# A change to a kernel

A Trainium2 kernel in raw Bass. Each change is traced through the code before it is run; then its result is given, and at the end why.

## The inputs

From the reference program:

~~~python
D_MODEL = 2048
BATCH = 1
SEQ = 256
DEPTH = 1
D_MIX = D_MODEL
D_SSM = D_MIX // 2
D_ATTN = D_MIX - D_SSM
HEAD_DIM = 64
N_HEADS = D_ATTN // HEAD_DIM
SSM_GROUP = 16
N_SSM_GROUPS = D_SSM // SSM_GROUP
SSM_STATE = 64
DILATIONS = ((128, 1), (512, 4), (2048, 16))
D_FF = ((8 * D_MODEL // 3 + 127) // 128) * 128
DT_MIN = 0.001
DT_MAX = 0.1
EPS = 1e-6
NEG_INF = -1e30
_first_inputs = first_inputs
_narrow_inputs = first_inputs
GRID_W = 64
CTX_LEN = 256
NH_A = 8
DK_A = 128
DV_A = 256
QK_A = NH_A * DK_A
V_A = NH_A * DV_A
CONV_W = 3
CHUNK = 64
M_INIT = -1e30
NH_B = 16
NKV_B = 4
HD_B = 128
Q_B = NH_B * HD_B
KV_B = NKV_B * HD_B
ROT_HALF = HD_B // 2
ROPE_THETA = 10000.0
Q_BLOCK = 128
ALPHA = (2 * DEPTH) ** 0.25
BETA = (8 * DEPTH) ** -0.25
KV_WIDTHS = (2 * QK_A, V_A, 4 * NH_A, KV_B, KV_B)
N_KV = 2 * QK_A + V_A + 4 * NH_A + 2 * KV_B
OUT_WIDTHS = (V_A, V_A, Q_B, Q_B, 2 * D_MODEL)
N_IN = N_KV + 2 * V_A + 2 * Q_B + 2 * D_MODEL
_drawn_inputs = setup_inputs
def setup_inputs(seed=0):
    out = dict(first_inputs(seed))
    for name, value in second_inputs(seed + 1).items():
        if name != "x":
            out[name + "_2"] = value
    return out
def setup_inputs(seed=0):
    import zlib
    import numpy as np
    out = dict(_drawn_inputs(seed))
    spreads = {}
    factors = {}
    for name, (base, spread) in spreads.items():
        noise = np.random.default_rng([zlib.crc32(name.encode()), seed]).standard_normal(out[name].shape)
        drawn = base * np.exp(spread * noise) if base else spread * noise
        out[name] = __import__('jax').numpy.asarray(drawn.astype(out[name].dtype))
    for name, factor in factors.items():
        out[name] = (out[name] * factor).astype(out[name].dtype)
    return out
~~~

## The kernel

This version passes the check below. Parts that the changes do not touch are left out, as marked.

~~~python
from contextlib import ExitStack
import numpy as np
import concourse.bass as bass
from concourse import mybir
F32 = mybir.dt.float32
F32R = mybir.dt.float32r
ALU = mybir.AluOpType
ACT = mybir.ActivationFunctionType
X_AXIS = mybir.AxisListType.X
P = 128
SEQ = 256
D = 2048
KT = D // P
D_FF = 5504
FT = D_FF // P
BLK = 512
# ... lines 17 to 22 left out
EPS = 1e-6
SLOTS = 4
LEAD = 4
BIG_NEG = -1e30
TWO_PI = 6.283185307179586
NH_A, DK_A, DV_A = 8, 128, 256
VA = DV_A + 1
NH_B, NKV_B, HD_B = 16, 4, 128
# ... lines 31 to 48 left out
AT = plan()
TOTAL_CHUNKS = AT["end"][0]
class Steps:
    def __init__(self, eng, sem):
        self.eng, self.sem, self.n = eng, sem, 0
    def did(self, ins):
        self.n += 1
        ins.then_inc(self.sem, 1)
        return self.n
    def settle(self):
        self.eng.wait_ge(self.sem, self.n)
def build(nc, A, out):
    ctx = ExitStack()
    with ctx:
        def sem(name):
            return ctx.enter_context(nc.semaphore(name))
        top = [16512]
        def at(name, shape, dt=F32, offset=None):
            size = 4 * int(np.prod(shape[1:]))
            if offset is None:
                offset = top[0]
                top[0] += -(-size // 32) * 32
            assert offset + size <= 229344, (name, offset, size)
            return nc.alloc_sbuf_tensor_at(name, shape, dt, offset=offset)
        class Region:
            def __init__(self, offset):
                self.o = offset
            def __call__(self, name, shape, dt=F32):
                t = at(name, shape, dt, offset=self.o)
                self.o += -(-4 * int(np.prod(shape[1:])) // 32) * 32
                return t
        resid = at("resid", [P, 2, D])
        act_hi = at("act_hi", [P, KT, SEQ], F32R)
        act_lo = at("act_lo", [P, KT, SEQ], F32R)
# ... lines 83 to 88 left out
        ident = at("ident_sb", [P, P])
        gains = at("gains_sb", [P, 4, KT])
        stat = at("stat", [P, 64])
        stage0_dscale = top[0]
        dscale = at("dscale", [P, 2, P])
        dscale_att = at("dscale_att", [P, 2, P])
        row_stats = at("row_stats", [P, 2, 4, 6])
        token_norm = at("token_norm", [P, 16])
        row_mv = token_norm[:, 0:4].rearrange("p (h v) -> p h v", h=2)
        norm_mean, norm_root, rstd, row_sq = (token_norm[:, 4 + 2 * n:6 + 2 * n] for n in range(4))
        c_pairs = at("c_pairs", [P, KT + 15, 2])
        pick = at("pick", [P, 2, 2])
        b_mod_col = at("b_mod_col", [P, 3 * KT])
        mod_col = at("mod_col", [P, 3 * KT, 2])
        eye32 = at("eye32", [P, 32])
        stage0 = top[0]
        r = Region(stage0)
        g_hi = r("g_hi", [P, FT, SEQ], F32R)
        g_lo = r("g_lo", [P, FT, SEQ], F32R)
        silu_gate = r("silu_gate", [P, 2, BLK])
# ... lines 109 to 114 stand in the diff
        w_raw_ready = [sem(f"w_raw_ready{s}") for s in range(SLOTS)]
        w_hi_done, w_lo_done, w_used = sem("w_hi_done"), sem("w_lo_done"), sem("w_used")
        fetched = [sem("fetched_a"), sem("fetched_b")]
        consts_ready = sem("consts_ready")
        x_ready = [sem(f"x_ready{q}") for q in range(4)]
        tt_turned, tt_hi, tt_lo, pst_evac = sem("tt_turned"), sem("tt_hi"), sem("tt_lo"), sem("pst_evac")
        cn_mean, cn_root, cn_rstd = sem("cn_mean"), sem("cn_root"), sem("cn_rstd")
# ... lines 122 to 129 left out
        cx_loaded, cx_ready, cx_turned, cx_hi, cx_lo = (
            sem("cx_" + n) for n in ("loaded", "ready", "turned", "hi", "lo"))
        steps = None
# ... lines 133 to 135 left out
        def load_chunk(sp, s, src, c=None):
# ... lines 137 to 140 left out
            sp.dma_start(view, src).then_inc(w_raw_ready[s % SLOTS], 16)
        def round_chunk(act, s, c=None, q=None):
# ... lines 143 to 146 left out
            if not isinstance(c, int) or c >= SLOTS:
                act.wait_ge(w_used, c - SLOTS + 1)
            act.activation(w_hi[:, s % SLOTS, :], w_raw[:, s % SLOTS, :], ACT.Copy).then_inc(w_hi_done, 1)
# ... lines 150 to 164 left out
        def block_product(pe, s0, c0, hi, lo, par, nch, pair, between=None, turning=None, n=BLK, halves=False):
            pe.wait_ge(fetched[par], pair + 1)
            for j in range(nch):
# ... lines 168 to 171 left out
                for kk in range(2):
# ... lines 173 to 175 left out
                    for h in range(2):
                        xh, xl = hi[:, k, h * P:(h + 1) * P], lo[:, k, h * P:(h + 1) * P]
# ... lines 178 to 181 left out
                    if halves and kk == 0:
                        between()
                mm.then_inc(w_used, 1)
                if between is not None:
# ... lines 186 to 198 stand in the diff
            for h in range(2):
                act.activation(junk[:, h, :], src[:, h, :], ACT.Square,
                               accum_out=stat[:, h:h + 1]).then_inc(nt_square, 1)
        def norm_root_act(act, name):
            act.wait_ge(nt_mean, turns[name][1] + 1)
            act.activation(stat[:, 4:6], stat[:, 2:4], ACT.Sqrt).then_inc(nt_root, 1)
        def norm_act(act, name, src, junk):
            norm_squares_act(act, src, junk)
            norm_root_act(act, name)
        def norm_mean_dve(dve, name, width=D):
            dve.wait_ge(nt_square, 2 * (turns[name][1] + 1))
            dve.tensor_scalar(stat[:, 2:4], stat[:, 0:2], 1.0 / width, EPS, ALU.mult, ALU.add).then_inc(nt_mean, 1)
        def norm_diag_dve(dve, name):
            dve.wait_ge(nt_root, turns[name][1] + 1)
            steps.did(dve.reciprocal(stat[:, 6:8], stat[:, 4:6]))
            steps.settle()
            for h in range(2):
                dve.tensor_scalar(dscale_of[name][:, h, :], ident[:], stat[:, 6 + h:7 + h], None,
                                  ALU.mult).then_inc(nt_diag, 1)
# ... lines 218 to 220 left out
        def turn_act(act, name, gain=None, dst=0, bias=None, tiles=None):
            t0, _, n, _ = turns[name]
            for k in tiles or range(n):
                act.wait_ge(nt_turned, t0 + k + 1)
                o, i = act_hi[:, dst + k, :], pst[:, (t0 + k) % 4, 0:SEQ]
                if bias is not None:
                    ins = act.activation(o, i, ACT.Identity, scale=gain[:, k:k + 1], bias=bias[:, k:k + 1])
                elif gain is not None:
                    ins = act.activation(o, i, ACT.Copy, scale=gain[:, k:k + 1])
                else:
                    ins = act.activation(o, i, ACT.Copy)
                ins.then_inc(nt_hi, 1)
        def turn_dve(dve, name, gain=None, dst=0, bias=None, tmp=None, tiles=None):
            t0, _, n, _ = turns[name]
            for k in tiles or range(n):
                dve.wait_ge(nt_hi, t0 + k + 1)
                o, i = act_lo[:, dst + k, :], pst[:, (t0 + k) % 4, 0:SEQ]
                hi = act_hi[:, dst + k, :].bitcast(F32)
                if bias is not None:
                    steps.did(dve.tensor_scalar(tmp[:, k % 2, :], i, gain[:, k:k + 1], bias[:, k:k + 1],
                                                ALU.mult, ALU.add))
                    steps.settle()
                    ins = dve.tensor_tensor(o, tmp[:, k % 2, :], hi, ALU.subtract)
                elif gain is not None:
                    ins = dve.scalar_tensor_tensor(out=o, in0=i, scalar=gain[:, k:k + 1], in1=hi,
                                                   op0=ALU.mult, op1=ALU.subtract)
                else:
                    ins = dve.tensor_tensor(o, i, hi, ALU.subtract)
                ins.then_inc(nt_lo, 1)
        class TurnedFirst:
            def __init__(self, pe, *parts, upto=None):
                self.pe, self.tiles, self.upto = pe, [], upto
                for name, src in parts:
                    t0, c0, n, normed = turns[name]
                    self.tiles += [(name, src, t0 + k, k, c0 if normed else None) for k in range(n)]
                self.t0, self.issued = self.tiles[0][2], 0
            def issue(self, upto):
                while self.issued < min(upto, len(self.tiles)):
                    name, src, t, k, c0 = self.tiles[self.issued]
                    self.issued += 1
                    if c0 is not None and k == 0:
                        self.pe.wait_ge(nt_diag, 2 * (c0 + 1))
                    if t >= 4:
                        self.pe.wait_ge(nt_lo, t - 3)
                    for h in range(2):
                        o, lhs = pst[:, t % 4, h * P:(h + 1) * P], src[:, h, k * P:(k + 1) * P]
                        if c0 is not None:
                            mm = self.pe.matmul(o, lhs, dscale_of[name][:, h, :], start=True, stop=True)
                        else:
                            mm = self.pe.transpose(o, lhs, ident[:])
                    mm.then_inc(nt_turned, 1)
            def before_chunk(self, j):
                self.issue(4 * j + 6 if self.upto is None else self.upto[j])
                self.pe.wait_ge(nt_lo, self.t0 + 2 * j + 2)
# ... lines 275 to 286 left out
        ROW_GAINS = (0, 1, 3)
        def rows_hi_act(act, use, p):
            act.wait_ge(tt_turned, ROW_PAIRS * use + p + 1)
            for i in range(2):
                k = 2 * p + i
                ins = act.activation(act_hi[:, k, :], rows_bank(use, p)[:, i * SEQ:(i + 1) * SEQ], ACT.Copy,
                                     scale=gains[:, ROW_GAINS[use], k:k + 1])
# ... lines 294 to 302 left out
        def rows_stats_dve(dve, q):
            for h in range(2):
                steps.did(dve.bn_stats(row_stats[:, h, q, :], resid[:, h, q * BLK:(q + 1) * BLK]))
        def rows_mean_dve(dve, use):
            steps.settle()
            for h in range(2):
                steps.did(dve.bn_aggr(row_mv[:, h, :], row_stats[:, h, :, :]))
            steps.settle()
            steps.did(dve.tensor_tensor(row_sq, row_mv[:, :, 0], row_mv[:, :, 0], ALU.mult))
            steps.settle()
            dve.scalar_tensor_tensor(out=norm_mean, in0=row_mv[:, :, 1], scalar=EPS, in1=row_sq,
                                     op0=ALU.add, op1=ALU.add).then_inc(cn_mean, 1)
# ... lines 315 to 320 left out
        class RowsFirst:
            def __init__(self, pe, use, loaded=None):
                self.pe, self.use, self.loaded = pe, use, loaded
            def before_chunk(self, j):
                for p in range(2 * j, 2 * j + 2) if j < 2 else (4, 5) if j == 2 else (6, 7) if j == 4 else ():
                    if self.loaded is not None and p % 2 == 0:
                        self.pe.wait_ge(self.loaded[p // 2], 16)
                    if p >= 4:
                        self.pe.wait_ge(tt_lo, ROW_PAIRS * self.use + p - 3)
                    rows_turn_pe(self.pe, self.use, p)
                self.pe.wait_ge(tt_lo, ROW_PAIRS * self.use + j + 1)
# ... lines 332 to 346 left out
        class RowsLast:
            def __init__(self, pe):
                self.pe = pe
            def before_chunk(self, j):
                if j in (1, 2):
                    self.pe.wait_ge(tt_lo, ROW_PAIRS + 4)
                    lam_b_turn_pe(self.pe, j - 1)
                if j == 2:
                    self.pe.wait_ge(pst_evac, 2)
                    for p in (6, 7):
                        rows_turn_pe(self.pe, 1, p)
                self.pe.wait_ge(tt_lo, ROW_PAIRS + max(j, 1) + 1)
# ... lines 359 to 378 left out
        NB = 11
# ... lines 380 to 438 left out
        def ffn_sp(sp, name, w_gate, w_up, w_down, between=None):
# ... lines 440 to 524 left out
                def between():
                    if done[0] in MOD_BEHIND:
                        mod_chunk_pe(pe, n_use, blk, done[1])
                        done[1] += 1
                    done[0] += 1
# ... lines 530 to 541 left out
        def down_evacuated(eng, q, p, n_use):
            if q % 2:
                eng.wait_ge(pst_evac, 2 * n_use + (q + 1) // 2)
            else:
                eng.wait_ge(fetched[q // 2], p + NB + 2)
# ... lines 547 to 550 left out
        def cx_turn_pe(pe, h, g, p0):
# ... lines 552 to 554 left out
            if n == 0:
                pe.wait_ge(fetched[0], p0 + NB + 2)
# ... lines 557 to 561 left out
            mm.then_inc(cx_turned, 1)
        def cx_evacuations(q, j):
            return [(q - 1, g) for g, at_ in enumerate(CX_TURN_AT[q]) if j == at_ + LEAD]
        def cx_step_act(act, q, j):
            if (q, j) in CX_ROOT:
                act.wait_ge(cn_mean, CX_ROOT.index((q, j)) + 4)
                act.activation(norm_root[:, 0:1], norm_mean[:, 0:1], ACT.Sqrt).then_inc(cn_root, 1)
            for h, g in cx_evacuations(q, j):
                if h == 0 and g == 0:
                    act.wait_ge(mod_done, 1)
                act.wait_ge(cx_turned, 4 * h + g + 1)
                for t in range(4):
                    k = 4 * g + t
                    ins = act.activation(act_hi[:, k, h * P:(h + 1) * P], acc[:, 0, g % 2, t * P:(t + 1) * P], ACT.Identity,
# ... lines 576 to 587 stand in the diff
                dve.wait_ge(cn_root, CX_NORM.index((q, j)) + 4)
                steps.did(dve.reciprocal(rstd[:, 0:1], norm_root[:, 0:1]))
                steps.settle()
                dve.tensor_scalar(ctx_nat[:], ctx_nat[:], row_mv[:, 0, 0:1], rstd[:, 0:1],
                                  ALU.subtract, ALU.mult).then_inc(cx_ready, 1)
            for h, g in cx_evacuations(q, j):
# ... lines 594 to 599 left out
                dve.tensor_tensor(act_lo[:, 4 * g:4 * g + 4, h * P:(h + 1) * P], ctx_tmp[:],
                                  act_hi[:, 4 * g:4 * g + 4, h * P:(h + 1) * P].bitcast(F32), ALU.subtract).then_inc(cx_lo, 1)
                dve.wait_ge(cx_lo, 4 * h + g + 1)
        def down_pe(pe, name, n_use, chained):
            s0, p0 = AT[name]
            s1 = s0 + 16 * NB
            pe.wait_ge(g_lo_done, NB * (n_use + 1))
            for q in range(4):
                if q % 2 == 0:
                    pe.wait_ge(fetched[q // 2], p0 + NB + 1)
                for j in range(DOWN_CHUNKS):
                    if q == 0 and j == TURN_AT:
                        turn_gated(pe, n_use, NB - 1, p0 + NB - 1)
                    if q == 0 and j == DOWN_CHUNKS - 2:
                        pe.wait_ge(g_lo_done, NB * (n_use + 1) + 1)
# ... lines 615 to 639 left out
                    mm.then_inc(w_used, 1)
# ... lines 641 to 704 left out
        def stream_pe(pe, name, between=None, turning=None, halves=False):
            nch = job(name)[2]
            def body(i, s, c, p):
                for m in range(2):
                    block_product(pe, s + nch * m, c + nch * m, act_hi, act_lo, m, nch, p, between,
                                  turning if isinstance(i, int) and i == 0 and m == 0 else None, halves=halves)
            pairs(pe, name, body, between is not None, 0 if turning is None else 1)
        def stream_split(eng, name, fetch=None, between=None, unrolled=False, after=None):
            nch = job(name)[2]
            def body(i, s, c, p):
                for m in range(2):
                    if after is not None:
                        for j in range(nch):
                            split_ahead(eng, s + nch * m, 2 * nch, None, nch, j + LEAD, j + LEAD + 1)
                            after(eng, nch * m + j + LEAD)
                    elif between is None:
                        split_ahead(eng, s + nch * m, 2 * nch, None if isinstance(i, int) else i, nch)
                    else:
                        for j in range(nch):
                            between()
                            split_ahead(eng, s + nch * m, 2 * nch, None, nch, j + LEAD, j + LEAD + 1)
                    if fetch is not None:
                        eng.wait_ge(w_used, c + nch * (m + 1))
                        fetch(m, i * 2 + m, p)
            pairs(eng, name, body, between is not None or unrolled)
        def spread(step, eng, steps, *names, skip=0, parts=1, early=None):
            chunks = sum(job(name)[2] * job(name)[3] for name in names) * parts - skip
            state = [-skip, 0]
            def between():
                if early is not None:
                    early(eng, state[0] + skip)
                state[0] += 1
                while state[1] < state[0] * steps // chunks:
                    step(eng, state[1])
                    state[1] += 1
            return between
# ... lines 741 to 743 left out
        att = q_nat
# ... lines 745 to 861 left out
        def attention1_step_act(act, s):
            n = s - 1
            if 0 <= n < N_HEADS1:
# ... lines 865 to 867 left out
                for h, (a, b) in enumerate(((0, P), (P, 3 * P))):
                    ins = act.activation(probs[:, n % 2, a:b], scores[:, n % 2, a:b], ACT.Exp,
                                         bias=row_max[:, 2 * n + h:2 * n + h + 1],
                                         accum_out=row_sum[:, 2 * n + h:2 * n + h + 1])
# ... lines 872 to 915 left out
        def ssm_params_pool(pool, steps):
            M, A_, S = ALU.mult, ALU.add, ALU.subtract
# ... lines 918 to 1090 left out
        def ssm_tables_pool(pool, steps):
            M, A_, S = ALU.mult, ALU.add, ALU.subtract
# ... lines 1093 to 1098 left out
            while w < FRAME:
# ... lines 1100 to 1104 left out
                tmp = turn_tmp[:, :, 0:w]
# ... lines 1106 to 1167 left out
        class InputTurns:
            def __init__(self, pe):
                self.pe = pe
            def before_chunk(self, j):
                if 1 <= j <= 4:
                    turn_qku_pe(self.pe, j - 1, j, "w_qkv")
# ... lines 1174 to 1189 left out
        def ssm_step_dve(dve, i):
            M, A_, S = ALU.mult, ALU.add, ALU.subtract
# ... lines 1192 to 1216 left out
        def ssm_steps_pool(pool, steps):
            M, A_, S = ALU.mult, ALU.add, ALU.subtract
# ... lines 1219 to 1255 left out
            def between():
                for _ in range(ATT1_PER_CHUNK):
                    step(eng, state[0])
                    state[0] += 1
# ... lines 1260 to 1297 left out
                    turn(eng, "att", gains[:, 2, 8:16], dst=8, tiles=left.pop(0))
# ... lines 1299 to 1304 left out
        def glu_sigmoid_act(act):
            for m in range(2):
                act.wait_ge(fetched[m], AT["w_out"][1] + 1)
# ... lines 1308 to 1335 left out
        keys_t, vals = r("keys_t", [P, NKV_B, 2 * SEQ]), r("vals", [P, 4, NKV_B * HD_B])
# ... lines 1337 to 1340 left out
        area3 = r.o
        ha = r("ha", [P, 2, D])
        area4 = r.o
        va = r("va", [P, 2, NH_A, VA])
        area5 = r.o
# ... lines 1346 to 1354 stand in the diff
        turn_tmp2 = at("turn_tmp2", [P, 2, SEQ], offset=r.o)
        kw = r("kw", [P, 2, 2, P])
        hn0 = r("hn0", [P, 3, 2 * NKV_B])
        assert r.o <= top2
        r = Region(area5)
        kb_nat = r("kb_nat", [P, 2, NKV_B * HD_B])
        conv_acc_x = at("conv_acc_x", [P, 4, SEQ], offset=r.o)
        rows_of = (rows_c, at("rows_x", [NH_A, 2, 4, SEQ], offset=r.o))
# ... lines 1363 to 1376 left out
        probs2 = at("probs2", [P, 2, BLK], offset=area5)
        probs2_t = at("probs2_t", [P, 2, BLK], offset=area5 + 4 * 2 * NKV_B * HD_B)
        gate_row, ln_w_row = at("gate_row", [P, D], offset=stage0), at("ln_w_row", [P, D], offset=stage0 + 4 * D)
        r = Region(area3)
# ... lines 1381 to 1388 stand in the diff
        cv_turned, cv_acc, cv_silu = sem("cv_turned"), sem("cv_acc"), sem("cv_silu")
        ones_set = sem("ones_set")
        ks_turned, ks_scaled, ks_prod, ks_done = (sem("ks_" + n) for n in ("turned", "scaled", "prod", "done"))
        ml_s, ml_m, ml_copy, ml_a, ml_mask, ml_exp, ml_ws, ml_num, ml_out = (
            sem("ml_" + n) for n in ("s", "m", "copy", "a", "mask", "exp", "ws", "num", "out"))
        hn_sq, hn_ms, hn_root, hn_turnable, hn_turned, hn_stored = (
            sem("hn_" + n) for n in ("sq", "ms", "root", "turnable", "turned", "stored"))
        gate_ready = sem("gate_ready")
        q_scaled, q_gained = sem("q_scaled"), sem("q_gained")
        a2_scores, a2_max, a2_probs, a2_turned, a2_out, a2_fetched = (
            sem("a2_" + n) for n in ("scores", "max", "probs", "turned", "out", "fetched"))
        a2_copied = sem("a2_copied")
        gr_diag, gr_row, gr_done = sem("gr_diag"), sem("gr_row"), sem("gr_done")
# ... lines 1402 to 1458 stand in the diff
                for k in range(KT):
                    xh, xl = act_hi[:, k, h * P:(h + 1) * P], act_lo[:, k, h * P:(h + 1) * P]
                    o, w = pst[:, 0, h * 64:(h + 1) * 64], gate_w_parts[:, k, :, :].rearrange("p a c -> p (a c)")
                    pe.matmul(o, xh, w, start=k == 0, stop=False)
                    mm = pe.matmul(o, xl, w, start=False, stop=k == KT - 1)
# ... lines 1464 to 1482 left out
        def gates_act_log(act, n_use):
# ... lines 1484 to 1486 left out
            act.activation(gate_tmp[:], gate_tmp[:], ACT.Exp, scale=-1.0).then_inc(gt_ln, 1)
            act.wait_ge(gt_ln, 3 * n_use + 2)
            act.activation(gate_tmp[:], gate_tmp[:], ACT.Ln, bias=1.0).then_inc(gt_ln, 1)
# ... lines 1490 to 1497 left out
        def gates_dve_pre(dve, n_use):
# ... lines 1499 to 1502 left out
            dve.tensor_tensor(gate_pre[:], gate_pre[:], by_part[:, 1], A_).then_inc(gt_pre, 1)
        def gates_dve_log(dve, n_use):
            dve.wait_ge(gt_ln, 3 * n_use + 3)
            dve.wait_ge(gt_pre, n_use + 1)
            dve.scalar_tensor_tensor(out=gate_log[:], in0=gate_pre[:], scalar=0.0, in1=gate_tmp[:],
                                     op0=ALU.min, op1=S_).then_inc(gt_log, 1)
# ... lines 1509 to 1554 left out
        def conv_step_pe(pe, use, g):
# ... lines 1556 to 1558 left out
            src = (ck_nat, qk_nat)[use]
# ... lines 1560 to 1586 left out
        def conv_step_act(act, use, g):
            act.wait_ge(cv_acc, 2 * use + g + 1)
            dst = (ck_t, ck_t, q_c, k_c)[2 * use + g // 2][:, 4 * (g % 2):4 * (g % 2) + 4, :]
# ... lines 1590 to 1608 left out
        def state_step_act(act, s):
            if s < NH_A:
# ... lines 1611 to 1613 left out
                for d in range(2):
                    for h in range(2):
                        ins = act.activation(kw[:, d, h, :], pst[:, s % 2, h * P:(h + 1) * P], ACT.Copy,
                                             scale=w_col[:, h, d, s:s + 1])
# ... lines 1618 to 1622 left out
        CTX_STEPS = 2 + NH_A + 1 + 3
        CTX_TURN = 2 + NH_A + 1
        def ctx_step_pe(pe, s):
# ... lines 1626 to 1637 left out
        def ctx_step_act(act, s):
# ... lines 1639 to 1648 left out
        def ctx_step_dve(dve, s):
# ... lines 1650 to 1735 left out
        def mlstm_step_act(act, s):
            if s < NU:
# ... lines 1738 to 1745 left out
                act.activation(q_in[:, s % 2, :], m_bc[:, s % 2, 0:SEQ], ACT.Exp, scale=-1.0,
                               bias=m_bc[:, s % 2, SEQ:SEQ + 1]).then_inc(ml_a, 1)
# ... lines 1748 to 1754 left out
            if s >= 5 and s % 2 == 1:
                head = (s - 5) // 2
                act.wait_ge(ml_out, 2 * head + 2)
                for h in range(2):
                    act.activation(squares[:], ha[:, h, head * DV_A:(head + 1) * DV_A], ACT.Square,
                                   accum_out=stat[:, 20 + 8 * h + head:21 + 8 * h + head]).then_inc(hr_sq, 1)
# ... lines 1761 to 1814 left out
        def gated_dve(dve, dst, base, kind=None):
# ... lines 1816 to 1832 left out
        def qk_norm(use):
            src, gain, n = ((ckb_nat, k_gain, NKV_B), (kb_nat, k_gain, NKV_B), (qb_nat, q_gain, NH_B))[use]
# ... lines 1835 to 1839 left out
        def q_squares_act(act, h, n0):
            act.wait_ge(fetched[0], AT["x_z"][1] + 1)
            act.wait_ge(fetched[1], AT["x_z"][1] + 1)
            for n in range(n0, n0 + 8):
# ... lines 1844 to 1846 left out
                act.activation(q_squares[:, n % 2, :], qb_nat[:, h, n * HD_B:(n + 1) * HD_B], ACT.Square,
                               accum_out=hn[:, 0, c:c + 1]).then_inc(hn_sq, 1)
        def qk_part_dve(dve, use, h, part):
            src, gain, n, dst, hs = qk_norm(use)
# ... lines 1851 to 1900 left out
        def qk_turn_pe(pe, use, b):
            dst = qk_norm(use)[3]
# ... lines 1903 to 1980 left out
        def attention2_step_act(act, s):
            u = s - 1
            if 0 <= u < NQ:
# ... lines 1984 to 1986 left out
                act.activation(probs2[:, u % 2, :], pst[:, u % 2, :], ACT.Exp, scale=SCALE_B,
                               bias=row2[:, 0, u:u + 1], accum_out=row2[:, 1, u:u + 1]).then_inc(a2_probs, 1)
# ... lines 1989 to 1994 left out
        def attention2_step_dve(dve, s):
            u = s - 4
            if 0 <= u < NQ:
# ... lines 1998 to 2001 left out
                dve.tensor_scalar(ob[:, h, head * HD_B:(head + 1) * HD_B], pst[:, 3, 0:HD_B],
                                  row2[:, 2, u:u + 1], None, M_).then_inc(a2_fetched, 1)
            if s < NQ:
# ... lines 2005 to 2007 left out
                dve.tensor_scalar(row2[:, 0, s:s + 1], row2[:, 2, s:s + 1], -SCALE_B, None, M_).then_inc(a2_max, 1)
# ... lines 2009 to 2012 left out
        def ba_fetch(dve):
            def fetch(m, blk, p):
                o = sg_a[:, :, bass.ds(blk * BLK, BLK)]
                dve.tensor_tensor(o, o, acc[:, m, :, :], M_).then_inc(fetched[m], 1)
            return fetch
        bb_prod = sem("bb_prod")
        def bb_fetch(dve):
            def fetch(m, blk, p):
                o, g = (x[:, :, bass.ds(blk * BLK, BLK)] for x in (sg_a, sg_b))
                dve.tensor_tensor(g, g, acc[:, m, :, :], M_).then_inc(bb_prod, 1)
                dve.wait_ge(bb_prod, blk + 1)
                dve.tensor_tensor(o, o, g, A_).then_inc(fetched[m], 1)
# ... lines 2025 to 2046 left out
        def wo_fetch(dve):
            def fetch(m, blk, p):
                t = sg_b[:, :, bass.ds(blk * BLK, BLK)]
                o = resid[:, :, bass.ds(blk * BLK, BLK)]
                g = gate_row[:, bass.ds(blk * BLK, BLK)].unsqueeze(1).broadcast_to([P, 2, BLK])
                dve.tensor_tensor(t, acc[:, m, :, :], g, M_).then_inc(bb_prod, 1)
                dve.wait_ge(bb_prod, blk + 5)
                dve.scalar_tensor_tensor(out=o, in0=o, scalar=ALPHA, in1=t, op0=M_, op1=A_).then_inc(fetched[m], 1)
                dve.wait_ge(fetched[m], p + 2)
# ... lines 2056 to 2062 stand in the diff
            steps.settle()
            for h in range(2):
                steps.did(dve.bn_aggr(row_mv[:, h, :], row_stats[:, h, :, :]))
            steps.settle()
            dve.tensor_scalar(norm_mean, row_mv[:, :, 1], EPS, None, A_).then_inc(cn_mean, 1)
            dve.wait_ge(ln_loaded, 32)
            for n, (h, cs) in enumerate(END_PARTS):
                o = resid[:, h, cs]
# ... lines 2071 to 2077 stand in the diff
                                         op0=M_, op1=A_).then_inc(end_done, 1)
        B2_LOADS = ((gate_w[:], "gate_w"), (conv_w[:], "conv_w"),
                    (conv_b[:], "conv_b"), (mh_col[:], "mh_col"), (rope[:], "rope"))
        B2_ROWS = ((b_if_row[:], "b_if_2"), (q_gain[:], "q_norm_w_2"), (k_gain[:], "k_norm_w_2"))
        N_B2 = len(B2_LOADS) + len(B2_ROWS)
        block = ctx.enter_context(nc.Block())
        @block.sync
        def _(sp):
            sp.dma_start(ident[:], A["ident"]).then_inc(consts_ready, 16)
# ... lines 2087 to 2101 left out
            for n, (h, cs) in enumerate(END_PARTS):
                sp.wait_ge(end_done, n + 1)
                sp.dma_start(out.rearrange("(h p) d -> p h d", p=P)[:, h, cs], resid[:, h, cs]).then_inc(out_done, 16)
            sp.wait_ge(out_done, 64)
        @block.scalar
        def _(act):
# ... lines 2108 to 2117 left out
            act.wait_ge(w_used, AT["glu"][0])
# ... lines 2119 to 2129 left out
            act.wait_ge(w_used, AT["w_out"][0])
# ... lines 2131 to 2134 left out
            turn_act(act, "att", gains[:, 2, 8:16], dst=8, tiles=(0, 1))
# ... lines 2136 to 2142 left out
            act.activation(gate_w_hi, gate_w[:], ACT.Copy).then_inc(gw_hi, 1)
            def store(place):
                def fetch(m, blk, p):
                    act.activation(place(blk), acc[:, m, :, :], ACT.Copy).then_inc(fetched[m], 1)
                return fetch
            def store_values(dst):
                def fetch(m, blk, p):
                    act.activation(dst[:, :, bass.ds(blk * 2, 2), 0:DV_A],
                                   acc[:, m, :, :].rearrange("p h (n v) -> p h n v", v=DV_A), ACT.Copy).then_inc(fetched[m], 1)
                return fetch
# ... lines 2153 to 2162 stand in the diff
            stream_split(act, "x_kv", store(lambda blk: vals[:, 2:4, :] if blk else kb_nat[:]), between)
            stream_split(act, "x_o", gated_act(act, ACT.Sigmoid, 0), between)
            head_norm_act(act)
            stream_split(act, "x_q", store(lambda blk: qb_nat[:, :, bass.ds(blk * BLK, BLK)]))
            stream_split(act, "x_z", gated_act(act, ACT.Silu, 4), spread(xz_step_act, act, XZ_STEPS, "x_z"))
            stream_split(act, "x_ga", sg_fetch(act, sg_a), spread(attention2_step_act, act, ATT2_STEPS, "x_ga"))
            stream_split(act, "x_zb", gated_act(act, ACT.Silu, 8))
            stream_split(act, "x_gb", sg_fetch(act, sg_b))
            turn_act(act, "ha", mh_col)
# ... lines 2172 to 2178 left out
        def _(dve):
            nonlocal steps
            steps = Steps(dve, dve_steps)
            dve.sem_inc(fetched[0], 1)
            dve.sem_inc(fetched[1], 1)
            dve.sem_inc(g_lo_done, 1)
            dve.sem_inc(mod_copied, 1)
# ... lines 2186 to 2189 left out
            dve.memset(c_pairs[:, KT:, :], 0.0).then_inc(c_silu, 1)
# ... lines 2191 to 2213 left out
            turn_dve(dve, "att", gains[:, 2, 8:16], dst=8, tiles=(0, 1))
# ... lines 2215 to 2217 left out
            ffn_dve(dve, "ffn2", 1)
            down_dve(dve, "ffn2", 1, False)
            dve.wait_ge(gw_hi, 1)
            dve.tensor_tensor(gate_w_lo, gate_w[:], gate_w_hi.bitcast(F32), ALU.subtract).then_inc(gw_lo, 1)
            stream_split(dve, "ctx_k", between=spread(ck_step_dve, dve, CK_STEPS, "ctx_k"))
            dve.memset(va[:, :, :, DV_A:VA], 1.0)
            dve.memset(ones_row[:], 1.0).then_inc(ones_set, 1)
# ... lines 2225 to 2232 stand in the diff
            stream_split(dve, "x_o", gated_dve(dve, ha, 0, "o"), between)
            head_norm_dve(dve)
            stream_split(dve, "x_q")
            stream_split(dve, "x_z", gated_dve(dve, ha, 4, "z"), spread(xz_step_dve, dve, XZ_STEPS, "x_z"))
            stream_split(dve, "x_ga", between=spread(attention2_step_dve, dve, ATT2_STEPS, "x_ga"))
            stream_split(dve, "x_zb", gated_dve(dve, ob, 8))
            stream_split(dve, "x_gb")
            turn_dve(dve, "ha", mh_col)
# ... lines 2241 to 2247 left out
        def _(pe):
# ... lines 2249 to 2257 left out
            for m in range(2):
                pe.wait_ge(fetched[m], AT["w_out"][1] + 1)
            stream_pe(pe, "w_out", turning=TurnedFirst(pe, ("ssm", ssm_y), ("att", att),
                                                       upto=(6, 8, 8, 12, 14, 16, 16, 16)))
            for m in range(2):
                pe.wait_ge(fetched[m], AT["ffn2"][1] + 1)
            ffn_pe(pe, "ffn2", 1, RowsFirst(pe, 2))
            down_pe(pe, "ffn2", 1, False)
            pe.wait_ge(pst_evac, 4)
            pe.wait_ge(cx_lo, 8)
# ... lines 2268 to 2276 stand in the diff
            stream_pe(pe, "x_v", between=spread(xv_step_pe, pe, XV_STEPS, "x_v"))
            between = spread(mlstm_step_pe, pe, MLSTM_STEPS, "x_kv", "x_o")
            stream_pe(pe, "x_kv", between=between)
            stream_pe(pe, "x_o", between=between)
            stream_pe(pe, "x_q")
            stream_pe(pe, "x_z", between=spread(xz_step_pe, pe, XZ_STEPS, "x_z"))
            stream_pe(pe, "x_ga", between=spread(attention2_step_pe, pe, ATT2_STEPS, "x_ga"))
            stream_pe(pe, "x_zb")
# ... lines 2285 to 2287 left out
            for m in range(2):
                pe.wait_ge(fetched[m], AT["wo"][1] + 1)
# ... lines 2290 to 2292 left out
        def _(pool):
            steps = Steps(pool, pool_steps)
            pool.wait_ge(w_used, 8)
            for dst, name in ((pr(LDT), "ssm_log_dt"), (pr(LR), "ssm_a_re"), (pr(LI), "ssm_a_im")):
                pool.dma_start(dst, A[name]).then_inc(ssm_consts, 16)
# ... lines 2298 to 2300 left out
            pool.wait_ge(w_used, AT["w_u"][0])
            for dst, name in ((b_re[:], "ssm_b_re"), (b_im[:], "ssm_b_im")):
                pool.dma_start(dst, A[name]).then_inc(b_ready, 16)
# ... lines 2304 to 2308 left out
            for dst, name in B2_LOADS:
                pool.dma_start(dst, A[name]).then_inc(b2_consts, 16)
            for dst, name in B2_ROWS:
                pool.dma_start(dst, A[name].partition_broadcast(P)).then_inc(b2_consts, 16)
            pool.wait_ge(w_used, AT["ffn2"][0])
            mod_loads_pool(pool, "ffn2")
            for h in range(2):
                if h:
                    pool.wait_ge(cx_turned, 4)
# ... lines 2318 to 2324 stand in the diff
            for h in range(2):
                q_gain_pool(pool, h)
            pool.wait_ge(nt_turned, turns["ha"][0] + 16)
            pool.dma_start(ln_w_row[:], A["ln_w_2"].partition_broadcast(P)).then_inc(ln_loaded, 16)
# ... lines 2329 to 2398 left out
~~~

## The check

Each version is built for the chip and then run in the instruction-level simulator with its race detector on. The run must end, and the outputs must be finite and agree with the reference within bounds. A version can fail by a data race, a semaphore race, a deadlock, NaN or inf, wrong values, a read of memory that it has not written, or a refusal by the build. The simulator fills memory that was never written with NaN and refuses most reads of bytes that still belong to an earlier tile.

## Change 1, to the kernel above

~~~diff
--- before.py
+++ after.py
@@ -109,6 +109,8 @@
         gated = r("gated", [P, 2, BLK])
         ctx_nat = at("ctx_nat", [P, D], offset=r.o - 4 * 4 * BLK)
         ctx_tmp = at("ctx_tmp", [P, 4, P], offset=stage0_dscale)
+        cx_stats = at("cx_stats", [P, 4, 6], offset=stage0_dscale)
+        fin_row = at("fin_row", [P, D], offset=r.o - 4 * 4 * BLK)
         top_ffn = r.o
         acc = ctx.enter_context(nc.psum_tensor("acc", [P, 2, 2, BLK], F32))
         pst = ctx.enter_context(nc.psum_tensor("pst", [P, 4, BLK], F32))
@@ -186,13 +188,13 @@
                     between()
         turns = {}
         turn_count = [0, 0, 0]
-        dscale_of = {name: dscale for name in ("ssm", "u_x")}
+        dscale_of = {"ssm": dscale}
         dscale_of["att"] = dscale_att
         def plan_turn(name, n, normed):
             turns[name] = (turn_count[0], turn_count[1], n, normed)
             turn_count[0] += n
             turn_count[1] += int(normed)
-        for name, n, normed in (("ssm", 8, True), ("att", 8, True), ("u_x", 16, True),
+        for name, n, normed in (("ssm", 8, True), ("att", 8, True),
                                 ("ha", 16, False), ("ob", 16, False), ("merge", 16, False)):
             plan_turn(name, n, normed)
         def norm_squares_act(act, src, junk):
@@ -576,12 +578,15 @@
                                          scale=mod_col[:, KT + k, 1:2], bias=mod_col[:, k, 1:2])
                 ins.then_inc(cx_hi, 1)
         def cx_step_dve(dve, q, j):
+            if q and j == LEAD + 1:
+                dve.wait_ge(*((pst_evac, 2 + q // 2) if q % 2 == 0 else (fetched[q // 2], AT["ffn2"][1] + NB + 2)))
+                rows_stats_dve(dve, q - 1)
             if (q, j) in CX_STATS:
                 dve.wait_ge(cx_loaded, 16 * (CX_STATS.index((q, j)) + 1))
                 for b in range(4):
-                    steps.did(dve.bn_stats(row_stats[:, 0, b, :], ctx_nat[:, b * BLK:(b + 1) * BLK]))
-                steps.settle()
-                steps.did(dve.bn_aggr(row_mv[:, 0, :], row_stats[:, 0, :, :]))
+                    steps.did(dve.bn_stats(cx_stats[:, b, :], ctx_nat[:, b * BLK:(b + 1) * BLK]))
+                steps.settle()
+                steps.did(dve.bn_aggr(row_mv[:, 0, :], cx_stats[:]))
                 steps.settle()
                 dve.tensor_scalar(norm_mean[:, 0:1], row_mv[:, 0, 1:2], EPS, None, ALU.add).then_inc(cn_mean, 1)
             if (q, j) in CX_NORM:
@@ -1346,9 +1351,8 @@
         r = Region(area1)
         ck_nat, ckb_nat, conv_acc_c = r("ck_nat", [P, 2, HALF]), r("ckb_nat", [P, 2, BLK]), r("conv_acc_c", [P, 4, SEQ])
         assert r.o <= area2
-        cen, qk_nat = at("cen", [P, 2, D], offset=area3), at("qk_nat", [P, 2, D], offset=area3)
-        fin_row = at("fin_row", [P, D], offset=area5)
-        ha_squares = at("ha_squares", [P, 2, D], offset=area4)
+        cen, qk_nat = at("cen", [P, 2, D], offset=stage0), at("qk_nat", [P, 2, D], offset=area3)
+        ux_t = at("ux_t", [P, KT, SEQ], offset=area3)
         r = Region(area5)
         ck_t = r("ck_t", [P, NH_A, SEQ])
         rows_c = at("rows_c", [NH_A, 2, 4, SEQ], offset=area5)
@@ -1381,8 +1385,7 @@
         ln_b_row, diag_g, ones_full = r("ln_b_row", [P, D]), r("diag_g", [P, 4, P]), r("ones_full", [P, P])
         b2_consts, fin_loaded, mask_loaded, ln_loaded = (
             sem(n) for n in ("b2_consts", "fin_loaded", "mask_loaded", "ln_loaded"))
-        cen_sum, x1_half = sem("cen_sum"), sem("x1_half")
-        cen_done, fin_sq, fin_ms, fin_root, x1_done = (sem(n) for n in ("cen_done", "fin_sq", "fin_ms", "fin_root", "x1_done"))
+        ux_ready, ux_turned, ux_stored, ux_hi, ux_lo = (sem("ux_" + n) for n in ("ready", "turned", "stored", "hi", "lo"))
         gw_hi, gw_lo = sem("gw_hi"), sem("gw_lo")
         gt_prod, gt_pre, gt_ln, gt_log, gt_rows, gt_exp_in, gt_exp, gt_w, gt_cols, gt_done = (
             sem("gt_" + n) for n in ("prod", "pre", "ln", "log", "rows", "exp_in", "exp", "w", "cols", "done"))
@@ -1402,57 +1405,87 @@
         end_done = sem("end_done")
         hr_sq, hr_ms, hr_root = (sem("hr_" + n) for n in ("sq", "ms", "root"))
         M_, A_, S_ = ALU.mult, ALU.add, ALU.subtract
-        def row_sums_act(act, src, junk):
-            for h in range(2):
-                act.activation(junk[:, h, :], src[:, h, :], ACT.Copy, accum_out=stat[:, 8 + h:9 + h]).then_inc(cen_sum, 1)
-        def centre_dve(dve, use, dst, src):
-            dve.wait_ge(cen_sum, 2 * use + 2)
-            steps.did(dve.tensor_scalar(stat[:, 10:12], stat[:, 8:10], 1.0 / D, None, M_))
-            steps.settle()
-            for h in range(2):
-                dve.tensor_scalar(dst[:, h, :], src[:, h, :], stat[:, 10 + h:11 + h], None, S_).then_inc(cen_done, 1)
-        CK_STEPS = 11
+        CK_STEPS = 8
         def ck_step_act(act, s):
+            if s in (1, 5):
+                act.wait_ge(cn_mean, 6 + s // 4)
+                act.activation(norm_root, norm_mean, ACT.Sqrt).then_inc(cn_root, 1)
+        def ck_step_dve(dve, s):
             if s == 0:
-                for m in range(2):
-                    act.wait_ge(fetched[m], AT["ctx_k"][1] + 1)
-                act.wait_ge(pst_evac, 4)
+                dve.wait_ge(pst_evac, 4)
+                rows_stats_dve(dve, 3)
+                rows_mean_dve(dve, 3)
+            elif s == 2:
+                dve.wait_ge(cn_root, 6)
+                steps.did(dve.reciprocal(rstd, norm_root))
+                steps.settle()
+                dve.wait_ge(fin_loaded, 16)
+            if s in (2, 3):
+                h = s - 2
+                steps.did(dve.scalar_tensor_tensor(out=resid[:, h, :], in0=resid[:, h, :], scalar=rstd[:, h:h + 1],
+                                                   in1=fin_row[:], op0=M_, op1=M_))
+                steps.settle()
+                for b in range(4):
+                    steps.did(dve.bn_stats(row_stats[:, h, b, :], resid[:, h, b * BLK:(b + 1) * BLK]))
+            if s == 4:
+                steps.settle()
                 for h in range(2):
-                    ins = act.activation(cen[:, h, :], resid[:, h, :], ACT.Square, accum_out=stat[:, 12 + h:13 + h])
-                ins.then_inc(fin_sq, 1)
-            elif s == 2:
-                act.wait_ge(fin_ms, 1)
-                act.activation(stat[:, 16:18], stat[:, 14:16], ACT.Sqrt).then_inc(fin_root, 1)
-            elif s == 5:
-                act.wait_ge(x1_done, 1)
-                row_sums_act(act, resid, cen)
-            elif s == 7:
-                act.wait_ge(cen_done, 2)
-                norm_squares_act(act, cen, ha_squares)
-            elif s == 9:
-                norm_root_act(act, "u_x")
-        def ck_step_dve(dve, s):
-            if s == 1:
-                dve.wait_ge(fin_sq, 1)
-                dve.tensor_scalar(stat[:, 14:16], stat[:, 12:14], 1.0 / D, EPS, M_, A_).then_inc(fin_ms, 1)
-            elif s == 3:
-                dve.wait_ge(fin_root, 1)
-                steps.did(dve.reciprocal(stat[:, 18:20], stat[:, 16:18]))
-                steps.settle()
-                dve.wait_ge(fin_loaded, 16)
-            if s in (3, 4):
-                h = s - 3
-                dve.scalar_tensor_tensor(out=resid[:, h, :], in0=resid[:, h, :], scalar=stat[:, 18 + h:19 + h],
-                                         in1=fin_row[:], op0=M_, op1=M_).then_inc(x1_half, 1)
-            if s == 4:
-                dve.wait_ge(x1_half, 2)
-                dve.sem_inc(x1_done, 1)
+                    steps.did(dve.bn_aggr(row_mv[:, h, :], row_stats[:, h, :, :]))
+                steps.settle()
+                dve.tensor_scalar(norm_mean, row_mv[:, :, 1], EPS, None, A_).then_inc(cn_mean, 1)
             elif s == 6:
-                centre_dve(dve, 0, cen, resid)
-            elif s == 8:
-                norm_mean_dve(dve, "u_x")
-            elif s == 10:
-                norm_diag_dve(dve, "u_x")
+                dve.wait_ge(cn_root, 7)
+                steps.did(dve.reciprocal(rstd, norm_root))
+                steps.settle()
+            if s in (6, 7):
+                h = s - 6
+                dve.tensor_scalar(cen[:, h, :], resid[:, h, :], row_mv[:, h, 0:1], rstd[:, h:h + 1], S_, M_).then_inc(ux_ready, 1)
+        UX_PAIRS = KT // 2
+        class UxTurns:
+            def __init__(self, pe):
+                self.pe, self.p = pe, 0
+            def __call__(self):
+                p, pe = self.p, self.pe
+                self.p += 1
+                if p >= UX_PAIRS:
+                    return
+                if p == 0:
+                    pe.wait_ge(ux_ready, 2)
+                    pe.wait_ge(gt_done, 1)
+                if p >= 4:
+                    pe.wait_ge(ux_stored, p - 3)
+                for t in range(2):
+                    for h in range(2):
+                        mm = pe.transpose(pst[:, p % 4, t * SEQ + h * P:t * SEQ + (h + 1) * P],
+                                          cen[:, h, (2 * p + t) * P:(2 * p + t + 1) * P], ident[:])
+                mm.then_inc(ux_turned, 1)
+        def ux_store_act(act):
+            n = [0]
+            def between():
+                p = n[0] - 2
+                n[0] += 1
+                if not 0 <= p < UX_PAIRS:
+                    return
+                act.wait_ge(ux_turned, p + 1)
+                for t in range(2):
+                    k = 2 * p + t
+                    ins = act.activation(ux_t[:, k, :], pst[:, p % 4, t * SEQ:(t + 1) * SEQ], ACT.Identity,
+                                         scale=mod_col[:, KT + k, 0:1], bias=mod_col[:, k, 0:1])
+                ins.then_inc(ux_stored, 1)
+            return between
+        def ux_hi_act(act, p):
+            if p < UX_PAIRS:
+                act.activation(act_hi[:, 2 * p:2 * p + 2, :], ux_t[:, 2 * p:2 * p + 2, :], ACT.Copy).then_inc(ux_hi, 1)
+        def ux_lo_dve(dve, p):
+            if p < UX_PAIRS:
+                dve.wait_ge(ux_hi, p + 1)
+                dve.tensor_tensor(act_lo[:, 2 * p:2 * p + 2, :], ux_t[:, 2 * p:2 * p + 2, :],
+                                  act_hi[:, 2 * p:2 * p + 2, :].bitcast(F32), S_).then_inc(ux_lo, 1)
+        class UxSplit:
+            def __init__(self, pe):
+                self.pe = pe
+            def before_chunk(self, j):
+                self.pe.wait_ge(ux_lo, j + 1)
         def gates_pe_product(pe, n_use):
             pe.wait_ge(gw_lo, 1)
             for h in range(2):
@@ -2056,7 +2089,7 @@
                 rows_stats_dve(dve, blk)
             return fetch
         def end_act(act):
-            act.wait_ge(cn_mean, 6)
+            act.wait_ge(cn_mean, 8)
             act.activation(norm_root, norm_mean, ACT.Sqrt).then_inc(cn_root, 1)
         END_PARTS = tuple((h, slice(c * HALF, (c + 1) * HALF)) for h in range(2) for c in range(2))
         def end_dve(dve):
@@ -2071,7 +2104,7 @@
                 steps.did(dve.scalar_tensor_tensor(out=o, in0=o, scalar=row_mv[:, h, 0:1], in1=ln_w_row[:, cs],
                                                    op0=S_, op1=M_))
                 if n == 0:
-                    dve.wait_ge(cn_root, 6)
+                    dve.wait_ge(cn_root, 8)
                     steps.did(dve.reciprocal(rstd, norm_root))
                 steps.settle()
                 dve.scalar_tensor_tensor(out=o, in0=o, scalar=rstd[:, h:h + 1], in1=ln_b_row[:, cs],
@@ -2153,10 +2186,13 @@
             stream_split(act, "ctx_k", store(lambda blk: ck_nat[:, :, blk * BLK:(blk + 1) * BLK]),
                          spread(ck_step_act, act, CK_STEPS, "ctx_k"))
             stream_split(act, "ctx_v", store_values(va), spread(cv_step_act, act, XV_STEPS, "ctx_v"))
-            stream_split(act, "ctx_kv", store(lambda blk: vals[:, 0:2, :] if blk else ckb_nat[:]))
-            turn_act(act, "u_x", mod_col[:, KT:2 * KT, 0], bias=mod_col[:, 0:KT, 0])
+            stream_split(act, "ctx_kv", store(lambda blk: vals[:, 0:2, :] if blk else ckb_nat[:]), ux_store_act(act))
+            act.wait_ge(w_used, AT["x_qk"][0])
+            act.wait_ge(ux_stored, UX_PAIRS)
+            for p in range(LEAD):
+                ux_hi_act(act, p)
             stream_split(act, "x_qk", store(lambda blk: qk_nat[:, :, blk * BLK:(blk + 1) * BLK]),
-                         spread(ctx_step_act, act, CTX_STEPS, "x_qk", skip=8))
+                         spread(ctx_step_act, act, CTX_STEPS, "x_qk", skip=8, early=lambda act, n: ux_hi_act(act, n + LEAD)))
             act.wait_ge(ks_prod, NH_A)
             stream_split(act, "x_v", store_values(va), spread(xv_step_act, act, XV_STEPS, "x_v"))
             between = spread(mlstm_step_act, act, MLSTM_STEPS, "x_kv", "x_o")
@@ -2225,8 +2261,10 @@
             dve.wait_ge(ones_set, 1)
             stream_split(dve, "ctx_v", between=spread(cv_step_dve, dve, XV_STEPS, "ctx_v"))
             stream_split(dve, "ctx_kv")
-            turn_dve(dve, "u_x", mod_col[:, KT:2 * KT, 0], bias=mod_col[:, 0:KT, 0], tmp=turn_tmp2)
-            stream_split(dve, "x_qk", between=spread(ctx_step_dve, dve, CTX_STEPS, "x_qk", skip=8))
+            for p in range(LEAD):
+                ux_lo_dve(dve, p)
+            stream_split(dve, "x_qk", between=spread(ctx_step_dve, dve, CTX_STEPS, "x_qk", skip=8,
+                                                     early=lambda dve, n: ux_lo_dve(dve, n + LEAD)))
             stream_split(dve, "x_v", between=spread(xv_step_dve, dve, XV_STEPS, "x_v"))
             between = spread(mlstm_step_dve, dve, MLSTM_STEPS, "x_kv", "x_o")
             stream_split(dve, "x_kv", between=between)
@@ -2268,9 +2306,9 @@
             stream_pe(pe, "ctx_k")
             gates_pe_product(pe, 0)
             stream_pe(pe, "ctx_v", spread(cv_step_pe, pe, XV_STEPS, "ctx_v"))
-            stream_pe(pe, "ctx_kv")
-            pe.wait_ge(gt_done, 1)
-            stream_pe(pe, "x_qk", spread(ctx_step_pe, pe, CTX_STEPS, "x_qk", skip=8), TurnedFirst(pe, ("u_x", cen)))
+            stream_pe(pe, "ctx_kv", UxTurns(pe))
+            pe.wait_ge(ux_stored, UX_PAIRS)
+            stream_pe(pe, "x_qk", spread(ctx_step_pe, pe, CTX_STEPS, "x_qk", skip=8), UxSplit(pe))
             pe.wait_ge(gt_pre, 2)
             for m in range(2):
                 pe.wait_ge(fetched[m], AT["x_v"][1] + 1)
@@ -2318,7 +2356,7 @@
                 else:
                     pool.wait_ge(g_turned, 2 * NB)
                 pool.dma_start(ctx_nat[:], A["ctx_2"].rearrange("(h p) d -> p h d", p=P)[:, h, :]).then_inc(cx_loaded, 16)
-            pool.wait_ge(w_used, AT["ctx_k"][0])
+            pool.wait_ge(cx_turned, 8)
             pool.dma_start(fin_row[:], A["final_norm"].partition_broadcast(P)).then_inc(fin_loaded, 16)
             pool.wait_ge(gt_prod, 2)
             pool.dma_start(neg_mask[:], A["neg_mask"]).then_inc(mask_loaded, 16)
~~~

### Trace

1. Hunks in order.
- Names: `cx_stats` at `stage0_dscale`; `fin_row` over `ctx_nat`'s 8192 bytes.
- Turns: "u_x" leaves `turns` and `dscale_of`.
- `cx_step_dve`: new `rows_stats_dve(dve, q - 1)`; context statistics move from `row_stats` to `cx_stats`.
- Layout: `cen` moves from `area3` to `stage0`; `ux_t` at `area3`; old `fin_row` and `ha_squares` go.
- Semaphores: the `cen_*`, `fin_*` and `x1_*` names go, except `fin_loaded`; five `ux_*` arrive.
- CK steps: 11 become 8, using `norm_mean`, `norm_root`, `rstd`, `row_mv`. New helpers `UxTurns`, `ux_store_act`, `ux_hi_act`, `ux_lo_dve`, `UxSplit`.
- End: `cn_mean` and `cn_root` waits 6 become 8.
- ACT, DVE, PE streams: u_x is turned inside "ctx_kv" and split at the start of "x_qk".
- Pool: `fin_row` load waits `cx_turned` 8.

2. `cx_stats` needs 96 bytes and shares them with `ctx_tmp`. Can either overwrite the other while live? Both are DVE buffers. Each `ctx_tmp` use ends with `dve.wait_ge(cx_lo, 4 * h + g + 1)`, and the `bn_aggr` that reads `cx_stats` is followed by `steps.settle()`. The old owner `dscale` is read by PE only for "ssm" in w_out, a full feed-forward earlier. Closed.

3. `rows_stats_dve(dve, q - 1)` reads `resid` quarter q-1. For q=2 the wait is `pst_evac` 2+1=3; `down_evacuated` for quarter 1, use 1, gives 2*1+(1+1)//2=3. For q=1 and q=3 it is `fetched[q // 2]` at p+NB+2, which equals the helper's `fetched[0]` and `fetched[1]` for quarters 0 and 2. Quarter 3 is taken at CK step 0 after `pst_evac` 4. Does DVE evacuate quarter q-1 itself after j = LEAD+1, and so wait on itself? The placement inside `down_dve` is left out. The context evacuations start at `at_ + LEAD` and reuse `acc`, which suggests that quarter is already out by j=5. No printed line makes a cycle.

4. Could context statistics still spoil quarter statistics in `row_stats`? They go to `cx_stats` now, which is why the buffer was split. `row_mv[:, 0, :]` is still shared, but `rows_mean_dve(dve, 3)` rewrites it in CK step 0, after every context tile has been normalised and its `cx_lo` waited on.

5. Counts of `cn_mean`: `CX_ROOT.index + 4` says three increments come before the context, whose two make 5. `rows_mean_dve` makes 6, CK step 4 makes 7, the end 8. `ck_step_act` waits 6 + s//4: s=1 gives 6, s=5 gives 7. `end_act` waits 8. `cn_root` goes 6, 7, 8, matching the DVE waits at s=2, s=6 and the end.

6. Reuse hazards. DVE rewrites `norm_mean` at s=4 after waiting `cn_root` 6, so the first Sqrt has read it. ACT rewrites `norm_root` at s=5 after `cn_mean` 7, which follows the settled reciprocal of s=2. `rstd` is rewritten at s=6, after the `resid` scaling of s=2 and s=3 was settled. The VectorE page of the Trainium skill says that its drain does not make a same-engine read-after-write safe; here `steps.settle()` stands after each reciprocal, each scaling and each pair of `bn_aggr`. At s=6 `row_mv` was settled at s=4. Closed.

7. Arithmetic. `rows_mean_dve` forms variance + EPS + mean², the mean square the old Square path gave. Step 4 forms variance + EPS of the scaled `resid`, as the old centring did. `cen` becomes (x - mean)*rstd, and `ux_store_act` applies `mod_col` scale and bias. Same function.

8. `fin_row`: 2048*4 = 8192 bytes = 4*4*BLK, the exact span of `silu_gate` and `gated`, hence of `ctx_nat`. `cx_turned` counts 4 per half, so 8 means all PE reads of `ctx_nat` are complete; PE follows `cx_ready`, which follows the DVE reads. The second half was loaded only after `g_turned` 2*NB, so the gating buffers are dead. DVE waits `fin_loaded` 16 before reading. Does a second-block buffer at that offset get written before s=3? The layout lines around `area1` are left out; nothing printed shows it.

9. `cen` at `stage0` covers `g_hi` bytes. DVE writes it at s=6, after waiting `pst_evac` 4, so the last down quarter has left PSUM and PE has finished with `g_hi`. `gate_row` and `ln_w_row` share the address but belong to the end; the `ln_w_row` load waits the "ha" turns, and the `gate_row` write is left out. Other tenants of `stage0` in ctx_k to ctx_kv are in left-out lines.

10. `UxTurns` over ctx_kv. Widths give 2*512 columns, two blocks of 8 chunks, so 16 calls. After chunk 0, p=0 waits `ux_ready` 2 and `gt_done` 1, then fills bank 0 with 4*128 fp32 = 2 KiB. p=4 waits `ux_stored` 1, so bank 0 was read; p=7 waits 4. ACT stores p=n-2 at n=2..9 with `ux_turned` p+1.

11. Deadlock between them? At n=2 ACT waits for `ux_turned` 1, having split chunks 0 to 5; PE needs only chunk 0. At p=7 PE needs the store of pair 3 from n=5, before the ACT block fetch at n=8. Pairs 6 and 7 are stored at n=8 and 9, after PE issued them. No cycle.

12. Are reads of `pst` from ctx_v still in flight at p=0? Those step lines are left out. PE's wait on `gt_done` covers the gate readers, and the gate chain is long (pre, three ln, log, rows, exp, w, cols, done), but its order against any other read is not printed. This stays the open risk of a bank collision, which the PSUM page of the Trainium skill makes an error.

13. `act_hi` overwrite: ACT waits `w_used` at `AT["x_qk"][0]` before the first `ux_hi_act`, so PE has read all context chunks. DVE writes `act_lo` after `ux_hi`, which inherits that order. `ux_t` was awaited through `ux_stored` 8.

14. x_qk trips. Pairs 0 to 3 come before the stream; `early` receives n = state[0]+skip = 0, 1, 2, 3 and makes pairs 4 to 7; n=4 gives 8 and returns. With state[0] at -7 the floor quotient is negative, so no context step runs. PE chunk j, which uses k=2j and 2j+1, waits `ux_lo` j+1.

15. `qk_nat` shares `area3` with `ux_t`. ACT stores block 0 after `w_used` shows eight chunks, and PE passed `ux_lo` 8 for the eighth. So DVE's last read of `ux_t` is ordered first. `pe.wait_ge(ux_stored, UX_PAIRS)` frees `pst` for the context steps.

16. Turn indices: "ha" now starts at t=16 instead of 32; the bank modulo 4 is unchanged, and all waits read `turns`. No printed line still uses "u_x" or a removed semaphore. New operands are ordinary: PE transposes to PSUM, ACT reads of PSUM, DVE on SBUF.

17. Every printed count, order and lifetime agrees. The riskiest access is the first u_x transpose into `pst`, closed for the gates by `pe.wait_ge(gt_done, 1)`; next come the new homes of `cen` and `fin_row`. No certain fault was found, so a pass is forecast, with a data race as the main alternative.

Verdict before the run: it passes the check (chance of passing: 77 in 100).

### Result

The version passed the check. It also gave the right result on a Trainium2 chip.

## Why change 1 passed

A near version deadlocked:

~~~text
DeadlockException: Deadlock detected!
simulate(): machine quiescent with 48 timeline(s) still parked — deadlock:
  core 0 I-17242: parked on SemWait { wait: SyncWait { sync_type: semaphore, id: 145, ant_name: Some("cx_lo"), wait_mode: sem_ge_imm, wait_value: Some(5), wait_reg: None }, receive_overhead_ns: 29 }
  core 0 I-17261: p
~~~

From that version to this one:

~~~diff
--- before.py
+++ after.py
@@ -580,5 +580,5 @@
         def cx_step_dve(dve, q, j):
             if q and j == LEAD + 1:
-                dve.wait_ge(*((pst_evac, 3 + q // 2) if q % 2 == 0 else (fetched[q // 2], AT["ffn2"][1] + NB + 2)))
+                dve.wait_ge(*((pst_evac, 2 + q // 2) if q % 2 == 0 else (fetched[q // 2], AT["ffn2"][1] + NB + 2)))
                 rows_stats_dve(dve, q - 1)
             if (q, j) in CX_STATS:
~~~

The easiest place to break is the new wait in `cx_step_dve`: `(pst_evac, 2 + q // 2) if q % 2 == 0`. At q=2, j=LEAD+1 it must mean that quarter 1 has left PSUM. `down_evacuated` fixes that value in the code: for quarter 1 of use 1, 2*1+(1+1)//2 = 3, and 2+2//2 = 3. For odd q, `fetched[q // 2]` at `AT["ffn2"][1] + NB + 2` matches the same helper for quarters 0 and 2.

The near version waits for 3+2//2 = 4. The helper gives 4 only for quarter 3, which comes later in the same down product. DVE stands still in quarter 2, before its evacuations with h=1, whose first `cx_lo` value is 4*1+0+1 = 5. The message shows an instruction parked on `cx_lo` at 5. That instruction's engine is not printed; likely PE, wanting a context bank back before it turns more. Quarter 3 then cannot be reached, and `pst_evac` never becomes 4.

The deciding rule comes from the code: a wait inside a loop may ask only for a count that can be reached while the waiting engine stands there. Quarter 3's statistics stand after the loop, under `dve.wait_ge(pst_evac, 4)` in `ck_step_dve`.

The trace in hindsight. The forecast was right. Step 3 decided it: it recounted q=2 as `pst_evac` 3 against quarter 1, the very value the near version changes. It left the cycle question to the left-out body of `down_dve`; the pass settles that.

Step 8 is right but short in "The second half was loaded only after `g_turned` 2*NB": the `else` gives that wait to the first half, and the second waits `cx_turned` 4 under `if h:`. Pool meets the first wait before the second, so the order that step 8 needs holds.

Steps 8, 9 and 12 rested on left-out lines for tenants of `fin_row`, of `cen` and for reads of `pst`. The simulator's pass shows no race there; the chip gave the right result as well. Step 17 called the first u_x transpose the riskiest access, while the near run points at step 3's wait.

To carry over. When work on a finished quarter is moved into the loop that produces the quarters, recompute each semaphore value from the helper that defines evacuation. A value one too high asks for a quarter that the waiting engine itself holds up.
